# GQA branch: probability tiles and the PV output matmul regrouped so that both heads of a pair share one 512-column pass

A Trainium2 kernel in Tile, reviewed for correctness before it was run.

## The reference

~~~python
import math
import jax, jax.numpy as jnp
from jax import lax
import numpy as np
D_MODEL = 1024
BATCH = 1
SEQ = 1024
DEPTH = 2
MIX_WIDTH = D_MODEL
A_WIDTH = MIX_WIDTH // 2
B_WIDTH = MIX_WIDTH - A_WIDTH
A_HEADS = 4
A_V_HEAD = A_WIDTH // A_HEADS
A_QK_HEAD = A_V_HEAD // 2
B_HEAD = 64
B_Q_HEADS = B_WIDTH // B_HEAD
B_KV_HEADS = 2
B_REP = B_Q_HEADS // B_KV_HEADS
GRID_W = 64
ROPE_THETA = 10000.0
NUM_BUCKETS = 32
MAX_DISTANCE = 128
Q_BLOCK = 128
EPS = 1e-6
SPLIT_SIZES = [A_WIDTH, A_WIDTH, A_WIDTH, A_WIDTH,
               B_WIDTH, B_KV_HEADS * B_HEAD, B_KV_HEADS * B_HEAD, B_WIDTH]
IN_COLS = sum(SPLIT_SIZES)
SPLIT_POINTS = [int(v) for v in np.cumsum(SPLIT_SIZES)[:-1]]
kernel_name = "hymba_diffattn_gqa_axialrope_encoder"
def rms_norm(x, g):
    xf = x.astype(jnp.float32)
    y = xf * lax.rsqrt(jnp.mean(xf * xf, axis=-1, keepdims=True) + EPS)
    return (y * g.astype(jnp.float32)).astype(x.dtype)
def t5_bucket(rel):
    nb = NUM_BUCKETS // 2
    max_exact = nb // 2
    n = jnp.abs(rel)
    large = max_exact + (jnp.log(jnp.maximum(n, 1).astype(jnp.float32) / max_exact)
                         / math.log(MAX_DISTANCE / max_exact) * (nb - max_exact)).astype(jnp.int32)
    large = jnp.minimum(large, nb - 1)
    return jnp.where(rel > 0, nb, 0) + jnp.where(n < max_exact, n, large)
def axial_rope_angles(n):
    rows = n // GRID_W
    row = jnp.repeat(jnp.arange(rows, dtype=jnp.float32), GRID_W)
    col = jnp.tile(jnp.arange(GRID_W, dtype=jnp.float32), rows)
    axis_dim = B_HEAD // 2
    inv = ROPE_THETA ** (-jnp.arange(0, axis_dim, 2, dtype=jnp.float32) / axis_dim)
    ang = jnp.concatenate([row[:, None] * inv, col[:, None] * inv], axis=-1)
    return jnp.cos(ang), jnp.sin(ang)
def apply_rope(x, cos, sin):
    xf = x.astype(jnp.float32).reshape(*x.shape[:-1], -1, 2)
    x0, x1 = xf[..., 0], xf[..., 1]
    c = cos[None, :, None, :]
    s = sin[None, :, None, :]
    out = jnp.stack([x0 * c - x1 * s, x0 * s + x1 * c], axis=-1).reshape(x.shape)
    return out.astype(x.dtype)
def diff_attention(q, k, v, lam, rel_bias):
    bn, s_len, h, _, d = q.shape
    dv = v.shape[-1]
    nblk = s_len // Q_BLOCK
    q = q * (d ** -0.5)
    qb = q.reshape(bn, nblk, Q_BLOCK, h, 2, d).transpose(1, 4, 0, 3, 2, 5)
    kt = k.transpose(3, 0, 2, 1, 4)
    vt = v.transpose(0, 2, 1, 3)
    kpos = jnp.arange(s_len, dtype=jnp.int32)
    starts = jnp.arange(nblk, dtype=jnp.int32) * Q_BLOCK
    def block(args):
        qblk, start = args
        qpos = start + jnp.arange(Q_BLOCK, dtype=jnp.int32)
        bias = rel_bias[t5_bucket(kpos[None, :] - qpos[:, None])]
        bias = bias.astype(jnp.float32).transpose(2, 0, 1)
        sc = jnp.einsum('cbhqd,cbhkd->cbhqk', qblk, kt).astype(jnp.float32) + bias
        p = jax.nn.softmax(sc, axis=-1)
        a = p[0] - lam * p[1]
        return jnp.einsum('bhqk,bhkv->bhqv', a.astype(vt.dtype), vt)
    o = lax.map(block, (qb, starts))
    return o.transpose(1, 0, 3, 2, 4).reshape(bn, s_len, h, dv)
def gqa_attention(q, k, v):
    bn, s_len, _, d = q.shape
    nblk = s_len // Q_BLOCK
    q = q * (d ** -0.5)
    qb = q.reshape(bn, nblk, Q_BLOCK, B_KV_HEADS, B_REP, d).transpose(1, 0, 3, 4, 2, 5)
    kt = k.transpose(0, 2, 1, 3)
    vt = v.transpose(0, 2, 1, 3)
    def block(qblk):
        sc = jnp.einsum('bgrqd,bgkd->bgrqk', qblk, kt).astype(jnp.float32)
        p = jax.nn.softmax(sc, axis=-1).astype(vt.dtype)
        return jnp.einsum('bgrqk,bgkd->bgrqd', p, vt)
    o = lax.map(block, qb)
    return o.transpose(1, 0, 4, 2, 3, 5).reshape(bn, s_len, B_Q_HEADS * d)
def setup_inputs(seed: int = 0) -> dict:
    key = jax.random.key(seed)
    ks = jax.random.split(key, 10)
    f32 = jnp.float32
    x = jax.random.normal(ks[0], (BATCH, SEQ, D_MODEL), f32)
    rel_bias = 0.5 * jax.random.normal(ks[1], (NUM_BUCKETS, A_HEADS), f32)
    pre_norm_g = 1.0 + 0.05 * jax.random.normal(ks[2], (DEPTH, D_MODEL), f32)
    w_in = jax.random.normal(ks[3], (DEPTH, D_MODEL, IN_COLS), f32) * D_MODEL ** -0.5
    diff_lambda = 0.1 * jax.random.normal(ks[4], (DEPTH, 4, A_QK_HEAD), f32)
    diff_subln_g = 1.0 + 0.05 * jax.random.normal(ks[5], (DEPTH, A_V_HEAD), f32)
    q_norm_g = 1.0 + 0.05 * jax.random.normal(ks[6], (DEPTH, B_HEAD), f32)
    k_norm_g = 1.0 + 0.05 * jax.random.normal(ks[7], (DEPTH, B_HEAD), f32)
    w_out = jax.random.normal(ks[8], (DEPTH, MIX_WIDTH, D_MODEL), f32) * MIX_WIDTH ** -0.5
    post_norm_g = 1.0 + 0.05 * jax.random.normal(ks[9], (DEPTH, D_MODEL), f32)
    return {"x": x, "rel_bias": rel_bias, "pre_norm_g": pre_norm_g, "w_in": w_in,
            "diff_lambda": diff_lambda, "diff_subln_g": diff_subln_g,
            "q_norm_g": q_norm_g, "k_norm_g": k_norm_g, "w_out": w_out,
            "post_norm_g": post_norm_g}
def reference(x, rel_bias, pre_norm_g, w_in, diff_lambda, diff_subln_g, q_norm_g, k_norm_g,
              w_out, post_norm_g):
    bn, s_len, _ = x.shape
    cos, sin = axial_rope_angles(s_len)
    for l in range(DEPTH):
        h = rms_norm(x, pre_norm_g[l])
        proj = h @ w_in[l]
        aq, ak, av, ag, bq, bk, bv, bg = jnp.split(proj, SPLIT_POINTS, axis=-1)
        lam_init = 0.8 - 0.6 * math.exp(-0.3 * l)
        lp = diff_lambda[l].astype(jnp.float32)
        lam = jnp.exp(jnp.sum(lp[0] * lp[1])) - jnp.exp(jnp.sum(lp[2] * lp[3])) + lam_init
        oa = diff_attention(aq.reshape(bn, s_len, A_HEADS, 2, A_QK_HEAD),
                            ak.reshape(bn, s_len, A_HEADS, 2, A_QK_HEAD),
                            av.reshape(bn, s_len, A_HEADS, A_V_HEAD), lam, rel_bias)
        oa = rms_norm(oa, diff_subln_g[l]) * (1.0 - lam_init)
        ya = oa.reshape(bn, s_len, A_WIDTH) * jax.nn.silu(ag)
        q = apply_rope(rms_norm(bq.reshape(bn, s_len, B_Q_HEADS, B_HEAD), q_norm_g[l]), cos, sin)
        k = apply_rope(rms_norm(bk.reshape(bn, s_len, B_KV_HEADS, B_HEAD), k_norm_g[l]), cos, sin)
        ob = gqa_attention(q, k, bv.reshape(bn, s_len, B_KV_HEADS, B_HEAD))
        yb = ob * jax.nn.silu(bg)
        y = jnp.concatenate([ya, yb], axis=-1) @ w_out[l]
        x = x + rms_norm(y, post_norm_g[l])
    return x
_drawn_inputs = setup_inputs
def setup_inputs(seed=0):
    import zlib
    import numpy as np
    out = dict(_drawn_inputs(seed))
    spreads = {}
    factors = {'q_norm_g': 8.0, 'k_norm_g': 8.0}
    for name, (base, spread) in spreads.items():
        noise = np.random.default_rng([zlib.crc32(name.encode()), seed]).standard_normal(out[name].shape)
        drawn = base * np.exp(spread * noise) if base else spread * noise
        out[name] = __import__('jax').numpy.asarray(drawn.astype(out[name].dtype))
    for name, factor in factors.items():
        out[name] = (out[name] * factor).astype(out[name].dtype)
    return out
~~~

## The kernel before

This version passed the check below.

Parts that the change does not touch are left out, as marked.

~~~python
import math
from contextlib import ExitStack
import concourse.bass as bass
import concourse.tile as tile
from concourse import mybir
from concourse.masks import make_identity
from concourse._compat import with_exitstack
F32 = mybir.dt.float32
F32R = mybir.dt.float32r
AF = mybir.ActivationFunctionType
ALU = mybir.AluOpType
AX = mybir.AxisListType
PSUM = bass.MemoryType.PSUM
DRAM = bass.MemoryType.DRAM
P = 128
S = 1024
D = 1024
NT = 8
NK = 8
DEPTH = 2
EPS = 1e-6
AD = 4
BD = 2
CD = 1
PH = 1
ORD = ('tensor', 'vector', 'scalar', 'gpsimd')
YD = 2
LAG = 2
FILL = ((range(0, 3), range(3, 6), range(6, 8)), (range(0, 4), range(4, 8)))
DVE_OUT = (1, 3)
ENDING = (1, 2, 3, 4, 0, 5)
BIAS = 3
DUES = (0.5, 1.5)
QSIDE = lambda c: {0: c[:1], 1: c[1:]}
FD = 1
OUTORD = True
FT = 1
FQ = 6
WQL = (1, 4)
WQC = (3, 5, 7, 8)
LT = 6
# ... lines 42 to 44 left out
C_AQ, C_AK, C_AV, C_AG, C_BQ, C_BK, C_BG = 0, 512, 1024, 1536, 2048, 2560, 2816
@with_exitstack
def hybrid_encoder(ctx, tc, x, rel_bias, pre_norm_g, w_in, diff_lambda, diff_subln_g,
# ... lines 48 to 62 left out
    def pool(name, **kw):
        return ctx.enter_context(tc.tile_pool(name=name, **kw))
# ... lines 65 to 73 left out
    def h_tile(shape, dt=F32):
        return sb.tile(shape, dt, tag="h", name=nm("h"), bufs=10)
    def w_tile(shape, dt=F32R):
        return sb.tile(shape, dt, tag="w", name=nm("w"), bufs=8)
    def e_tile(shape=(P, 1024), dt=F32):
        return sb.tile(list(shape), dt, tag="e", name=nm("e"), bufs=6)
    def y_tile(shape=(P, D), dt=F32):
        return sb.tile(list(shape), dt, tag="y", name=nm("y"), bufs=8)
    def o_tile(shape=(P, 512)):
        return sb.tile(list(shape), F32, tag="o", name=nm("o"), bufs=2)
    def s_tile(n=1, tag="s", bufs=12):
        return sm.tile([P, n], F32, tag=f"{tag}{n}", name=nm("s"), bufs=bufs)
    def ps_s(shape=(P, 1024), dt=F32):
        return ps.tile(list(shape), dt, tag="S", name=nm("pS"), bufs=2)
    def ps_t(shape=(P, 512), dt=F32):
        return ps.tile(list(shape), dt, tag="T", name=nm("pT"), bufs=2)
    def ps_o():
        return ps.tile([P, 512], F32, tag="O", name=nm("pO"), bufs=2)
    def d_tile(shape, name):
        return dr.tile(shape, F32, tag=name, name=name)
# ... lines 94 to 99 left out
    identr = cst.tile([P, P], F32R, tag="identr", name="identr")
    dve.tensor_copy(identr, ident_w)
    ident = f(identr)
    mhalf = cst.tile([P, 16], F32, tag="mhalf", name="mhalf")
    gps.memset(mhalf, -0.5)
    x1_d = d_tile([S, D], "x1_d")
    def rpow(dst, src, scale, eps):
        n = src.shape[-1]
        dve.tensor_scalar(dst, src, scale, eps, ALU.mult, ALU.add)
        gps.tensor_tensor(dst, dst, mhalf[:, :n], ALU.pow)
    def split(hi, lo, src):
        act.copy(hi, src)
        dve.tensor_tensor(lo, src, f(hi), ALU.subtract)
# ... lines 113 to 123 left out
    def prenorm_b(t, ht, hT):
        c0 = (t % 4) * P
        for kh in range(2):
# ... lines 127 to 130 left out
            split(hT[0][kh][:, :, c0:c0 + P], hT[1][kh][:, :, c0:c0 + P], pT)
    def w_steps(src, c0, n=512, on_dve=()):
        his, los, loads, convs = [], [], [], []
        per = 2048 // n
        step = per // 2
        for k0 in range(0, NK, per):
            box, pair = [], []
            def load(q, k0=k0, box=box):
                if not box:
                    box.append(h_tile([P, per, n]))
                r0 = (k0 + q * step) * P
                nc.sync.dma_start(box[0][:, q * step:q * step + step, :],
                                  src[r0:r0 + step * P, c0:c0 + n].rearrange("(k p) c -> p k c", p=P))
            def conv(q, k0=k0, box=box, pair=pair):
                if not pair:
                    pair.extend(w_tile([P, per, n]) for _ in range(2))
# ... lines 147 to 156 left out
        return (his, los), loads, convs
    def load_w(src, c0, n=512, on_dve=()):
        w, loads, convs = w_steps(src, c0, n, on_dve)
        for fn, cv in zip(loads, convs):
            fn()
            cv()
        return w
    def mm3(dst, xh, xl, wh, wl, k):
        pe.matmul(dst, xh, wh, start=(k == 0), stop=False)
        pe.matmul(dst, xh, wl, start=False, stop=False)
        pe.matmul(dst, xl, wh, start=False, stop=(k == NK - 1))
    def mm_k(dst, hT, t, w, k):
        h, c0 = hT[t // 4], (t % 4) * P
        a, b = k // 4, k % 4
        mm3(dst, h[0][a][:, b, c0:c0 + P], h[1][a][:, b, c0:c0 + P], w[0][k], w[1][k], k)
    def mm_tok(dst, hT, t, w):
        for k in range(NK):
            mm_k(dst, hT, t, w, k)
    def mm_col(dst, h, w, cb):
        cs = slice(cb * P, cb * P + P)
        for k in range(NK):
# ... lines 178 to 180 left out
    def build_bias_rows():
# ... lines 182 to 184 left out
        parts = sm.tile([64, 4], F32R, tag="rbs", name="rbs")
# ... lines 186 to 213 left out
    def lambdas_of(l, dl):
        lam_init = 0.8 - 0.6 * math.exp(-0.3 * l)
        gsub = cst.tile([P, P], F32, tag="gsub", name=f"gsub{l}")
        neglam = cst.tile([P, 1], F32, tag="neglam", name=f"neglam{l}")
# ... lines 218 to 233 left out
    def load_gains(l):
        g = cst.tile([P, 2, 64], F32, tag="ng", name=f"ng{l}")
        gs = cst.tile([P, 2, 64], F32, tag="ngs", name=f"ngs{l}")
# ... lines 237 to 250 left out
    def layer(l, hT, ends, given):
# ... lines 252 to 262 left out
        def gate_post(t, gi, src):
# ... lines 264 to 267 left out
            if gi == 0:
                d4 = dst.rearrange("p (h c) -> p h c", c=P)
                g4 = gsub.rearrange("p (o c) -> p o c", o=1).broadcast_to([P, 4, P])
                dve.tensor_tensor(d4, d4, g4, ALU.mult)
        def rope_norm(src, t, nh, tab, eps, scale, dst):
            sq = e_tile((P, nh, 64))
            act.activation(sq, src, AF.Square)
# ... lines 275 to 288 left out
        def bkv_post(t, src):
            kv = src.rearrange("p (h c) -> p h c", c=64)
            kk = y_tile((P, 2, 64))
            scaled = rope_norm(kv[:, 0:2], t, 2, 2, EPS, 1.0 / 64, kk)
            sv = e_tile((P, 2, 2, 64), F32R)
            split(sv[:, :, 0, :], sv[:, :, 1, :], kv[:, 2:4])
            nc.sync.dma_start(bv_d[:, :, t, :], f(sv).rearrange("p h a c -> p h (a c)"))
            def rest():
# ... lines 297 to 299 left out
        def bkv_store(t, kk):
            def later():
                pk = ps_t((P, P))
                pe.transpose(pk, kk.rearrange("p h c -> p (h c)"), ident)
                sk = y_tile((P, 2, P), F32R)
                split(sk[:, 0, :], sk[:, 1, :], pk)
                for dup in range(2):
                    for kv in range(2):
                        nc.sync.dma_start(bk_d[dup * 64:dup * 64 + 64, kv, :, t * P:(t + 1) * P],
                                          f(sk)[kv * 64:kv * 64 + 64])
            return later
        def bq_post(t, src):
# ... lines 312 to 317 left out
        def bq_store(t, qq):
            pairs = qq.rearrange("p (i j) c -> p i (j c)", j=2)
            def later():
                sq_ = y_tile((P, 2, 4, P), F32R)
                pq = ps_t((P, 4, P))
                for i in range(4):
                    pe.transpose(pq[:, i, :], pairs[:, i, :], ident)
                split(sq_[:, 0], sq_[:, 1], pq)
                c0 = (t % 2) * P
                for hl in range(2):
                    for j in range(2):
                        dst = bq_d[:, hl * 64:hl * 64 + 64, t // 2, j * 256 + c0:j * 256 + c0 + P]
                        nc.sync.dma_start(dst.rearrange("h p c -> p h c"), f(sq_)[j * 64:j * 64 + 64, hl])
            return later
        def av_post(t, src):
# ... lines 333 to 338 left out
        def follow(n=512):
# ... lines 340 to 342 left out
            for _, fn in due:
                more = fn()
                if more:
                    queue.append((beat[0] + LAG, more))
        def tok_chunk(w, post, n=512, tiles=range(NT), side={}):
            for j, t in enumerate(tiles):
                pt = ps_o() if j % 2 else ps_s((P, 512))
                mm_tok(pt[:, :n], hT, t, w)
                more = post(t, pt[:, :n])
                follow(n)
                if more:
                    queue.append((beat[0], more))
                for fn in side.get(j, ()):
                    fn()
        def col_chunk(w, scale, store):
            for cb in range(4):
                pt = ps_s()
                for th in range(2):
                    mm_col(pt[:, th * 512:th * 512 + 512], hT[th], w, cb)
                    follow()
                hi = e_tile(dt=F32R)
                lo = e_tile(dt=F32R)
                act.activation(hi, pt, AF.Copy, scale=scale)
                dve.scalar_tensor_tensor(lo, pt, scale, f(hi), ALU.mult, ALU.subtract)
                store(cb, (f(hi), f(lo)))
        def store_q(h, parts):
            dst = aq_d[h].rearrange("d g (t x k) -> d (g t) x k", t=2, x=4)
            for i in range(2):
                for c in range(2):
                    nc.sync.dma_start(dst[:, :, 2 * i + c, :],
                                      parts[i][c * 64:c * 64 + 64].rearrange("d (t k) -> d t k", k=P))
        def store_k(h, parts):
            for i in range(2):
                nc.sync.dma_start(ak_d[h, i], parts[i])
        lo4, hi4 = range(4), range(4, 8)
        if l == 0:
            inorder[:] = [getattr(nc, n) for n in ORD0]
            xt = [None] * NT
            def load_x(t):
                xt[t] = y_tile()
# ... lines 383 to 386 left out
            load_x(1)
            raw = h_tile([P, NK, 256])
            hi, lo = w_tile([P, NK, 256]), w_tile([P, NK, 256])
            for k in (0, 4):
                nc.sync.dma_start(raw[:, k:k + 4, :], wl[k * P:k * P + 512, C_BK:C_BK + 256]
# ... lines 392 to 404 left out
            scale_of(1)
            w_kv = [[w[:, k, :] for k in range(NK)] for w in (hi, lo)]
            w_q, q_loads, q_convs = w_steps(wl, C_BQ, on_dve=(3,))
            for s in range(NT + 1):
# ... lines 409 to 412 left out
                if s == 0:
                    for k in range(0, NK, 2):
                        sl = slice(k, k + 2)
                        act.copy(hi[:, sl], raw[:, sl])
                        dve.tensor_tensor(lo[:, sl], raw[:, sl], f(hi[:, sl]), ALU.subtract)
                if s + 2 < NT:
                    scale_of(s + 2)
# ... lines 420 to 423 left out
                if 0 <= s - 1 < NT:
                    pt = ps_s((P, 512)) if s % 2 else ps_o()
                    mm_tok(pt[:, :256], hT, s - 1, w_kv)
                    outs[s - 1] = pt[:, :256]
# ... lines 428 to 444 left out
            def last_kv():
                lates[NT - 2] = fins[NT - 2]()
                return bkv_post(NT - 1, outs[NT - 1])
            queue.append((1, last_kv))
            for t in lates:
                queue.append((t - NT + LT, lates[t]))
            queue.append((5, lambda: lates[NT - 2]()))
            w_aq, loads, convs = w_steps(wl, C_AQ, on_dve=(1, 3))
            tok_chunk(w_q, bq_post, side={0: loads[:2], 1: convs[:1], 2: convs[1:2] + loads[2:], 4: convs[2:3],
                                          5: convs[3:]})
            for i, fn in enumerate(build_bias_rows()):
                queue.append((beat[0] + BIAS + i, fn))
        else:
            w_kv, w_q, q_convs, tables[0], gsub, neglam = given
            inorder[:] = [getattr(nc, n) for n in ORD2]
            ends[0]()
            ends[1]()
            queue.extend((i, fn) for i, fn in zip(DUES, ends[2:]))
            tok_chunk(w_kv, bkv_post, 256, lo4, side=QSIDE(q_convs))
            w_aq, loads, convs = w_steps(wl, C_AQ, on_dve=(1, 3))
# ... lines 465 to 470 left out
        inorder[:] = [nc.tensor]
        tok_chunk(load_w(wl, C_AG), lambda t, s: gate_post(t, 0, s))
        tok_chunk(load_w(wl, C_BG), lambda t, s: gate_post(t, 1, s))
        warm = s_tile()
        inorder[:] = [nc.scalar]
        act.activation(warm, neglam, AF.Exp)
        inorder[:] = [nc.tensor]
        w_av = load_w(wl, C_AV)
        tok_chunk(w_av, av_post, tiles=range(NT - 2))
        now = [0]
        trans, parts, later_q, fill = [], [], [], []
        def fill_av(t, cuts):
            box = []
            def part(ks):
                if not box:
                    box.append(ps_o())
                for k in ks:
                    mm_k(box[0], hT, t, w_av, k)
                if ks[-1] == NK - 1:
                    after(FD, lambda: av_post(t, box[0]))
            fill.extend(lambda ks=ks: part(ks) for ks in cuts)
        for t, cuts in zip((NT - 2, NT - 1), FILL):
            fill_av(t, cuts)
        def after(delay, fn, mid=False):
            later_q.append((now[0] + delay, mid, fn))
        def run_later(mid):
            due = [q for q in later_q if q[0] <= now[0] and q[1] == mid]
            later_q[:] = [q for q in later_q if q not in due]
            due = [q[2] for q in due]
            for fn in due:
                fn()
        def transpose_unit(e, aT, qi, pool_half):
            c0 = qi * P
            rest = []
            for kh in range(2):
                pT = ps_t((P, 4, P))
                for i in range(4):
                    k = kh * 4 + i
                    pe.transpose(pT[:, i, :], e[:, k * P:(k + 1) * P], ident)
                hi = aT[0][:, kh * 4:kh * 4 + 4, c0:c0 + P]
                lo = aT[1][:, kh * 4:kh * 4 + 4, c0:c0 + P]
                if kh == pool_half:
                    full = e[:, kh * 512:kh * 512 + 512].rearrange("p (k c) -> p k c", c=P)
                    act.copy(full, pT)
                    def fin(hi=hi, lo=lo, full=full):
                        gps.tensor_copy(hi, full)
                        gps.tensor_tensor(lo, full, f(hi), ALU.subtract)
                else:
                    act.copy(hi, pT)
                    def fin(hi=hi, lo=lo, pT=pT):
                        dve.tensor_tensor(lo, pT, f(hi), ALU.subtract)
                rest.append(fin)
            return rest
        def tick(item, nxt):
            rest = []
            if trans and trans[0][0] <= now[0]:
                rest = trans.pop(0)[1]()
            if item:
                item[0]()
            run_later(True)
            if nxt:
                nxt()
            if parts:
                parts.pop(0)()
            if fill:
                fill.pop(0)()
            if item:
                item[1]()
            for fn in rest:
                fn()
            run_later(False)
            now[0] += 1
        def a_items(q, K, T5, t, qi, aT, r0, out):
            bias = T5[:, 896 - P * t:896 - P * t + 1024]
            es = [None, None]
            sums = s_tile(2, "asum", 4)
            items = []
            for c in range(2):
                def scores(c=c, box=[]):
                    pS = ps_s()
                    for i in range(2):
                        x0 = qi * 512 + i * 256 + c * P
                        for kh in range(2):
                            n = slice(kh * 512, kh * 512 + 512)
                            pe.matmul(pS[:, n], q[:, x0:x0 + P], K[:, c, n], start=(i == 0), stop=(i == 1))
                    return pS
                def reduce(pS, c=c):
                    es[c] = e_tile()
                    m = s_tile()
                    dve.tensor_tensor_reduce(out=es[c], in0=pS, in1=bias, op0=ALU.add, op1=ALU.min,
                                             scale=1.0, scalar=3.0e38, accum_out=m)
                    return m
                def expo(pS, m, c=c):
                    act.activation(es[c], es[c], AF.Exp, bias=m, scale=-1.0, accum_out=sums[:, c:c + 1])
                    if c == 1:
                        after(CD, combine)
                items.append((scores, reduce, expo))
            def combine():
                rec = s_tile(2, "arec", 4)
                dve.reciprocal(rec, sums)
                cc = s_tile()
                dve.scalar_tensor_tensor(cc, sums[:, 0:1], neglam, rec[:, 1:2], ALU.mult, ALU.mult)
                dve.tensor_copy(r0[:, qi:qi + 1], rec[:, 0:1])
                a, b = es
                gps.tensor_scalar(b, b, cc, 0.0, ALU.mult, ALU.add)
                gps.tensor_tensor(a, a, b, ALU.add)
                def go():
                    return transpose_unit(a, aT, qi, None) + [lambda: parts.extend(out or [])]
                trans.append((now[0] + AD, go))
            return items
        def a_out(h, g, aT, r0):
            box = []
            def part(i):
                if i == 0:
                    box.append(ps_o())
                pO = box[0][:, 0:256]
                V = values[h]
                for k in (2 * i, 2 * i + 1):
                    pe.matmul(pO, V[:, 0, k, :], aT[0][:, k, :], start=(k == 0), stop=False)
                    pe.matmul(pO, V[:, 0, k, :], aT[1][:, k, :], start=False, stop=False)
                    pe.matmul(pO, V[:, 1, k, :], aT[0][:, k, :], start=False, stop=(k == NK - 1))
                if i == 3:
                    after(0, lambda: finish(box[0]))
            def finish(pO):
                oT = o_tile((P, 256))
                act.copy(oT, pO[:, 0:256])
                p4 = pO[:, 256:512].rearrange("p (q c) -> p q c", c=P)
                ms = s_tile(2, "oms", 3)
                yv = [ys[g * 2 + qi][:, h * P:(h + 1) * P] for qi in range(2)]
                def norm():
                    for qi in range(2):
                        pe.transpose(p4[:, qi, :], oT[:, qi * P:(qi + 1) * P], ident)
                    for qi in range(2):
                        act.activation(oT[:, :P], p4[:, qi, :], AF.Square, accum_out=ms[:, qi:qi + 1])
                    after(1, gate, True)
                def gate():
                    for qi in range(2):
                        dve.tensor_tensor(yv[qi], p4[:, qi, :], yv[qi], ALU.mult)
                    fr = s_tile(2, "ofr", 3)
                    gps.tensor_tensor(fr, r0, r0, ALU.mult)
                    gps.tensor_tensor(ms, ms, fr, ALU.mult)
                    gps.tensor_scalar(ms, ms, 1.0 / P, EPS, ALU.mult, ALU.add)
                    gps.tensor_tensor(ms, ms, mhalf[:, :2], ALU.pow)
                    gps.tensor_tensor(fr, ms, r0, ALU.mult)
                    for qi in range(2):
                        gps.tensor_scalar(yv[qi], yv[qi], fr[:, qi:qi + 1], 0.0, ALU.mult, ALU.add)
                after(1, norm)
            return [lambda i=i: part(i) for i in range(4)]
        def b_items(q, K, j, qi, bT, sr, out):
            es = []
            def scores():
                pS = ps_s()
                x0 = 1024 + j * 256 + qi * P
                for i in range(2):
                    for kh in range(2):
                        n = slice(kh * 512, kh * 512 + 512)
                        pe.matmul(pS[:, n], q[:, x0:x0 + P], K[:, i, n], start=(i == 0), stop=(i == 1))
                return pS
            def reduce(pS):
                m = s_tile()
                dve.tensor_reduce(out=m, in_=pS, axis=AX.X, op=ALU.max, negate=True)
                return m
            def expo(pS, m):
                e = e_tile()
                act.activation(e, pS, AF.Exp, bias=m, scale=1.0, accum_out=sr[:, j * 2 + qi:j * 2 + qi + 1])
                def go():
                    return transpose_unit(e, bT[j], qi, PH) + [lambda: parts.extend(out or [])]
                trans.append((now[0] + BD, go))
            return [(scores, reduce, expo)]
        def b_out(hp, g, BV, bT, sr):
            kv = hp // 2
            box, halves = [], []
            def part(j, i):
                if not halves:
                    halves.append(o_tile((P, 256)))
                if i == 0:
                    box.append(ps_o())
                pO = box[j][:, 0:256]
                for k in range(4 * i, 4 * i + 4):
                    pe.matmul(pO, BV[:, kv, k, :], bT[j][0][:, k, :], start=(k == 0), stop=False)
                    pe.matmul(pO, BV[:, kv, k, :], bT[j][1][:, k, :], start=False, stop=(k == NK - 1))
                if i == 1:
                    after(0, lambda: finish(j, box[j], halves[0]))
            def finish(j, pO, oT):
                mine = slice(j * 64, j * 64 + 64)
                other = slice(64 - j * 64, 128 - j * 64)
                act.copy(oT[mine], pO[other, 0:256])
                def add():
                    dve.tensor_tensor(oT[mine], oT[mine], pO[mine, 0:256], ALU.add)
                    if j == 1:
                        dve.reciprocal(sr, sr)
                        after(0, back)
                after(1, add, True)
                p4 = pO[:, 256:512].rearrange("p (q c) -> p q c", c=P)
                def back():
                    for qi in range(2):
                        pe.transpose(p4[:, qi, :], oT[:, qi * P:(qi + 1) * P], ident)
                    after(1, store, True)
                def store():
                    for qi in range(2):
                        for jj in range(2):
                            c0 = 512 + hp * P + jj * 64
                            yv = ys[g * 2 + qi][:, c0:c0 + 64]
                            dve.scalar_tensor_tensor(yv, p4[:, qi, jj * 64:jj * 64 + 64],
                                                     sr[:, jj * 2 + qi:jj * 2 + qi + 1], yv, ALU.mult, ALU.mult)
            return [[lambda j=j, i=i: part(j, i) for i in range(2)] for j in range(2)]
        def new_probs():
            return [w_tile([P, NK, 256]) for _ in range(2)]
        def load_q(h, g):
            q = h_tile([P, 1536], F32R)
            for half in range(2):
                nc.sync.dma_start(f(q)[half * 64:half * 64 + 64, :1024], aq_d[h, :, g, :])
            nc.sync.dma_start(f(q)[:, 1024:], bq_d[h, :, g, :])
            return q
        def load_ak(h):
            K = h_tile([P, 2, S], F32R)
            for i in range(2):
                nc.sync.dma_start(f(K)[i * 64:i * 64 + 64], ak_d[h, i].rearrange("(c p) t -> p c t", p=64))
            T5 = h_tile([P, 1920])
            rows_h = rep_d[h]
            nc.sync.dma_start(T5, bass.AP(tensor=rows_h.tensor, offset=rows_h.offset + 127,
                                          ap=[[2047, P], [1, 1920]]))
            return K, T5
        values = {}
        def load_av(h):
            values[h] = h_tile([P, 2, NT, P], F32R)
            nc.sync.dma_start(f(values[h]), av_d[h])
        def load_bk(kv):
            K = h_tile([P, 2, S], F32R)
            nc.sync.dma_start(f(K), bk_d[:, kv])
            return K
        w_half, half_loads, half_convs = w_steps(w_out[l], 0, on_dve=DVE_OUT)
        state = {"q": load_q(0, 0), "ak": load_ak(0), "bk": load_bk(0)}
        def all_items():
            for h in range(4):
                KA, T5 = state["ak"]
                if h:
                    load_av(h)
                if h == 0:
                    state["bv"] = h_tile([P, 2, NT, P], F32R)
                    nc.sync.dma_start(f(state["bv"]), bv_d)
                if h == 2:
                    state["bk"] = load_bk(1)
                BK, BV = state["bk"], state["bv"]
                for g in range(4):
                    q = state["q"]
                    if (h, g) != (3, 3):
                        state["q"] = load_q(h + (g + 1) // 4, (g + 1) % 4)
                    else:
                        for fn in half_loads:
                            fn()
                    if g == 0 and 0 < h < 3:
                        state["ak"] = load_ak(h + 1)
                    aT = new_probs()
                    bT = [None, None]
                    r0 = s_tile(2, "r0", 4)
                    sr = s_tile(4, "sr", 4)
                    a_parts = a_out(h, g, aT, r0)
                    b_parts = b_out(h, g, BV, bT, sr)
                    yield from a_items(q, KA, T5, g * 2, 0, aT, r0, None)
                    for j in range(2):
                        bT[j] = new_probs()
                        for qi in range(2):
                            if j and qi and not (h or g):
                                load_av(0)
                                state["ak"] = load_ak(1)
                            yield from b_items(q, BK, j, qi, bT, sr, b_parts[j] if qi else None)
                        if j == 0:
                            yield from a_items(q, KA, T5, g * 2 + 1, 1, aT, r0, a_parts)
        def y_transposed(t):
            both = h_tile([P, 2, NK, P], F32R)
            yT = [both[:, i] for i in range(2)]
            for kh in range(2):
                pT = ps_t((P, 4, P))
                for i in range(4):
                    k = kh * 4 + i
                    pe.transpose(pT[:, i, :], ys[t][:, k * P:(k + 1) * P], ident)
                sl = slice(kh * 4, kh * 4 + 4)
                split(yT[0][:, sl, :], yT[1][:, sl, :], pT)
            return yT
        inorder[:] = [getattr(nc, n) for n in ORD]
        stream = all_items()
        ahead = next(stream)
        held = ahead[0]()
        while ahead:
            cur, pS = ahead, held
            ahead = next(stream, None)
            got = []
            def reduce():
                got.append(cur[1](pS))
            def expo():
                cur[2](pS, got[0])
            def scores():
                got.append(ahead[0]())
            tick((reduce, expo), scores if ahead else None)
            held = got[1] if ahead else None
        yTs = []
        ending = half_convs + [lambda t=t: yTs.append(y_transposed(t)) for t in range(2)]
        step = 0
        while trans or parts or later_q:
            tick(None, None)
            for fn, at in zip(ending, ENDING):
                if at == step:
# ... lines 774 to 777 left out
        nc.sync.dma_start(g_post, bcast_row(post_norm_g[l:l + 1, :], D))
        if not last:
            g_pre = e_tile()
            nc.sync.dma_start(g_pre, bcast_row(pre_norm_g[l + 1:l + 2, :], D))
        def mm_out(dst, yT, w, cs=slice(0, 512)):
            for k in range(NK):
                mm3(dst, yT[0][:, k, :], yT[1][:, k, :], w[0][k][:, cs], w[1][k][:, cs], k)
        yn = [None] * NT
        ss = [[None] * NT for _ in range(2)]
        def out_half(nh, t, pY):
            if nh == 0:
                yn[t] = y_tile()
            j = o_tile()
            ss[nh][t] = s_tile(1, "oss", 12)
            act.activation(j, pY, AF.Square, accum_out=ss[nh][t])
            cols = slice(nh * 512, nh * 512 + 512)
            dve.tensor_tensor(yn[t][:, cols], pY, g_post[:, cols], ALU.mult)
        rs_post, rs_pre = [None] * NT, [None] * NT
        def post_scale(t):
            rs_post[t] = s_tile()
            dve.tensor_tensor(rs_post[t], ss[0][t], ss[1][t], ALU.add)
            rpow(rs_post[t], rs_post[t], 1.0 / D, EPS)
        def residual(t):
            rows = slice(t * P, (t + 1) * P)
            n = 512 if last and t == NT - 1 else D
            for c0 in range(0, D, n):
                cols = slice(c0, c0 + n)
                dve.scalar_tensor_tensor(yn[t][:, cols], yn[t][:, cols], rs_post[t], xts[t][:, cols],
                                         ALU.mult, ALU.add)
                nc.sync.dma_start((out[0] if last else x1_d)[rows, cols], yn[t][:, cols])
        def final_quarters(t):
            for b in range(2):
                cs = slice(b * 256, b * 256 + 256)
                cols = slice(512 + b * 256, 768 + b * 256)
                pY = ps_o()
                mm_out(pY[:, :256], yTs[t], w, cs)
                part = s_tile()
                act.activation(o_tile((P, 256)), pY[:, :256], AF.Square, accum_out=part)
                total = s_tile()
                dve.tensor_tensor(total, ss[b][t], part, ALU.add)
                ss[1][t] = total
                if b:
                    rpow(total, total, 1.0 / D, EPS)
                    rs_post[t] = total
                dve.tensor_tensor(yn[t][:, cols], pY[:, :256], g_post[:, cols], ALU.mult)
        def pre_scale(t):
            rs_pre[t] = row_scale(yn[t], xts[t])
# ... lines 825 to 829 left out
        for t in range(NT):
            if t + 2 < NT:
                yTs.append(y_transposed(t + 2))
            pY = ps_o()
            mm_out(pY, yTs[t], w)
            out_half(0, t, pY)
        w = load_w(w_out[l], 512)
        hN, xts, hooks, nxt = [], [None] * NT, {}, None
        if not last:
            n_kv, kv_loads, kv_convs = w_steps(w_in[l + 1], C_BK, 256)
            n_q, q_loads, q_convs = w_steps(w_in[l + 1], C_BQ, on_dve=(3,))
            for fn in kv_loads + q_loads[:2]:
                fn()
            box = []
            hooks = {0: kv_convs[:1], 1: kv_convs[1:] + [lambda: box.extend(load_tables(l + 1))],
                     2: q_convs[:1] + [lambda: box.append(load_gains(l + 1))],
                     3: q_convs[1:2] + [lambda: box.append(lambdas(l + 1))],
                     4: [lambda: box.append(box[3]()), lambda: fill_tables(box[0], box[1], box[2], 1, gps)],
                     5: [lambda: fill_tables(box[0], box[1], box[2], 0, gps)], 7: q_loads[2:]}
        everything = [nc.tensor, nc.vector, nc.scalar, nc.gpsimd]
        for t in range(NT):
            xts[t] = e_tile()
            nc.sync.dma_start(xts[t], (x[0] if l == 0 else x1_d)[t * P:(t + 1) * P, :])
            inorder[:] = everything if OUTORD else []
            if t >= 1:
                residual(t - 1)
            if not last:
                if t in (3, 7):
                    hN.append(new_h(t // 4))
                if t >= 2:
                    pre_normed(t - 2)
                if t >= 3:
                    pre_transposed(t - 3)
                if t >= 1:
                    pre_scale(t - 1)
            if last and t == NT - 1:
                final_quarters(t)
                break
# ... lines 868 to 873 left out
        if last:
            residual(NT - 1)
        else:
            nxt = n_kv, n_q, q_convs[2:], box[0], *box[4]
            def seventh():
                pre_normed(6)
                residual(7)
                pre_scale(7)
            ends = [lambda: pre_transposed(5), seventh, lambda: (pre_transposed(6), pre_normed(7))[:0],
                    lambda: pre_transposed(7)]
        inorder[:] = []
        return hN, nxt, ends
    hT = [new_h(0), new_h(1)]
    given, ends = None, []
    for l in range(DEPTH):
        hT, given, ends = layer(l, hT, ends, given)
def _constants():
# ... lines 891 to 900 left out
    tok = np.arange(S)
    ang = np.concatenate([(tok // 64).astype(np.float32)[:, None] * inv,
                          (tok % 64).astype(np.float32)[:, None] * inv], axis=1)
    cos, sin = np.cos(ang), np.sin(ang)
    c2 = np.repeat(cos, 2, axis=1)
# ... lines 906 to 908 left out
_INS = ['x', 'rel_bias', 'pre_norm_g', 'w_in', 'diff_lambda', 'diff_subln_g', 'q_norm_g', 'k_norm_g',
        'w_out', 'post_norm_g']
_OUTS = [((1, 1024, 1024), 'float32')]
def kernel(**inputs):
    import numpy as _np
    import concourse.bacc as _bacc
    import concourse.tile as _tile
    from concourse import mybir as _mybir
    from concourse.bass_utils import run_bass_kernel_spmd as _run
    nc = _bacc.Bacc("TRN2", target_bir_lowering=False, num_devices=1)
    onehot, rope = _constants()
    named = {name: _np.ascontiguousarray(inputs[name]) for name in _INS}
# ... lines 921 to 923 left out
    for name, a in named.items():
        arrays[f"in_{name}_dram"] = a
        args.append(nc.dram_tensor(f"in_{name}_dram", a.shape, _mybir.dt.from_np(a.dtype), kind="ExternalInput").ap())
    for i, (shape, dtype) in enumerate(_OUTS):
        dt = _mybir.dt.from_np(_np.dtype(dtype))
        args.append(nc.dram_tensor(f"out_{i}_dram", shape, dt, kind="ExternalOutput").ap())
# ... lines 930 to 935 left out
~~~

## The change

The grouped-query branch now computes P·V for both heads of a pair in one accumulation group of 512 columns instead of two groups of 256, so each load of the V weights serves twice as many moving columns. The transposed probabilities are kept as hi/lo tiles per key half, `[P, 4, 512]`, with the two heads and two query blocks side by side in the columns. `transpose_unit` takes its destinations directly, and `b_out` becomes four parts that use one PSUM bank, with a single finish/add/back/store chain.

~~~diff
--- before.py
+++ after.py
@@ -498,18 +498,16 @@
             later_q[:] = [q for q in later_q if q not in due]
             due = [q[2] for q in due]
             for fn in due:
                 fn()
-        def transpose_unit(e, aT, qi, pool_half):
-            c0 = qi * P
+        def transpose_unit(e, dst, pool_half):
             rest = []
             for kh in range(2):
                 pT = ps_t((P, 4, P))
                 for i in range(4):
                     k = kh * 4 + i
                     pe.transpose(pT[:, i, :], e[:, k * P:(k + 1) * P], ident)
-                hi = aT[0][:, kh * 4:kh * 4 + 4, c0:c0 + P]
-                lo = aT[1][:, kh * 4:kh * 4 + 4, c0:c0 + P]
+                hi, lo = dst[0][kh], dst[1][kh]
                 if kh == pool_half:
                     full = e[:, kh * 512:kh * 512 + 512].rearrange("p (k c) -> p k c", c=P)
                     act.copy(full, pT)
                     def fin(hi=hi, lo=lo, full=full):
@@ -574,9 +572,10 @@
                 a, b = es
                 gps.tensor_scalar(b, b, cc, 0.0, ALU.mult, ALU.add)
                 gps.tensor_tensor(a, a, b, ALU.add)
                 def go():
-                    return transpose_unit(a, aT, qi, None) + [lambda: parts.extend(out or [])]
+                    dst = [[t[:, kh * 4:kh * 4 + 4, qi * P:qi * P + P] for kh in range(2)] for t in aT]
+                    return transpose_unit(a, dst, None) + [lambda: parts.extend(out or [])]
                 trans.append((now[0] + AD, go))
             return items
         def a_out(h, g, aT, r0):
             box = []
@@ -633,36 +632,40 @@
             def expo(pS, m):
                 e = e_tile()
                 act.activation(e, pS, AF.Exp, bias=m, scale=1.0, accum_out=sr[:, j * 2 + qi:j * 2 + qi + 1])
                 def go():
-                    return transpose_unit(e, bT[j], qi, PH) + [lambda: parts.extend(out or [])]
+                    if not bT:
+                        bT.extend([w_tile([P, 4, 512]) for _ in range(2)] for _ in range(2))
+                    dst = [[bT[kh][i][:, :, j * 256 + qi * P:j * 256 + qi * P + P] for kh in range(2)] for i in range(2)]
+                    return transpose_unit(e, dst, PH) + [lambda: parts.extend(out or [])]
                 trans.append((now[0] + BD, go))
             return [(scores, reduce, expo)]
         def b_out(hp, g, BV, bT, sr):
             kv = hp // 2
-            box, halves = [], []
-            def part(j, i):
-                if not halves:
-                    halves.append(o_tile((P, 256)))
+            box = []
+            def part(i):
                 if i == 0:
                     box.append(ps_o())
-                pO = box[j][:, 0:256]
-                for k in range(4 * i, 4 * i + 4):
-                    pe.matmul(pO, BV[:, kv, k, :], bT[j][0][:, k, :], start=(k == 0), stop=False)
-                    pe.matmul(pO, BV[:, kv, k, :], bT[j][1][:, k, :], start=False, stop=(k == NK - 1))
-                if i == 1:
-                    after(0, lambda: finish(j, box[j], halves[0]))
-            def finish(j, pO, oT):
-                mine = slice(j * 64, j * 64 + 64)
-                other = slice(64 - j * 64, 128 - j * 64)
-                act.copy(oT[mine], pO[other, 0:256])
+                pO = box[0]
+                for k in range(2 * i, 2 * i + 2):
+                    hi, lo = bT[k // 4]
+                    pe.matmul(pO, BV[:, kv, k, :], hi[:, k % 4, :], start=(k == 0), stop=False)
+                    pe.matmul(pO, BV[:, kv, k, :], lo[:, k % 4, :], start=False, stop=(k == NK - 1))
+                if i == 3:
+                    after(0, lambda: finish(pO))
+            def finish(pO):
+                oT = o_tile((P, 256))
+                mine = [slice(j * 64, j * 64 + 64) for j in range(2)]
+                cols = [slice(j * 256, j * 256 + 256) for j in range(2)]
+                for j in range(2):
+                    act.copy(oT[mine[j]], pO[mine[1 - j], cols[j]])
                 def add():
-                    dve.tensor_tensor(oT[mine], oT[mine], pO[mine, 0:256], ALU.add)
-                    if j == 1:
-                        dve.reciprocal(sr, sr)
-                        after(0, back)
+                    for j in range(2):
+                        dve.tensor_tensor(oT[mine[j]], oT[mine[j]], pO[mine[j], cols[j]], ALU.add)
+                    dve.reciprocal(sr, sr)
+                    after(0, back)
                 after(1, add, True)
-                p4 = pO[:, 256:512].rearrange("p (q c) -> p q c", c=P)
+                p4 = pO[:, 0:256].rearrange("p (q c) -> p q c", c=P)
                 def back():
                     for qi in range(2):
                         pe.transpose(p4[:, qi, :], oT[:, qi * P:(qi + 1) * P], ident)
                     after(1, store, True)
@@ -672,9 +675,9 @@
                             c0 = 512 + hp * P + jj * 64
                             yv = ys[g * 2 + qi][:, c0:c0 + 64]
                             dve.scalar_tensor_tensor(yv, p4[:, qi, jj * 64:jj * 64 + 64],
                                                      sr[:, jj * 2 + qi:jj * 2 + qi + 1], yv, ALU.mult, ALU.mult)
-            return [[lambda j=j, i=i: part(j, i) for i in range(2)] for j in range(2)]
+            return [lambda i=i: part(i) for i in range(4)]
         def new_probs():
             return [w_tile([P, NK, 256]) for _ in range(2)]
         def load_q(h, g):
             q = h_tile([P, 1536], F32R)
@@ -721,21 +724,20 @@
                             fn()
                     if g == 0 and 0 < h < 3:
                         state["ak"] = load_ak(h + 1)
                     aT = new_probs()
-                    bT = [None, None]
+                    bT = []
                     r0 = s_tile(2, "r0", 4)
                     sr = s_tile(4, "sr", 4)
                     a_parts = a_out(h, g, aT, r0)
                     b_parts = b_out(h, g, BV, bT, sr)
                     yield from a_items(q, KA, T5, g * 2, 0, aT, r0, None)
                     for j in range(2):
-                        bT[j] = new_probs()
                         for qi in range(2):
                             if j and qi and not (h or g):
                                 load_av(0)
                                 state["ak"] = load_ak(1)
-                            yield from b_items(q, BK, j, qi, bT, sr, b_parts[j] if qi else None)
+                            yield from b_items(q, BK, j, qi, bT, sr, b_parts if j and qi else None)
                         if j == 0:
                             yield from a_items(q, KA, T5, g * 2 + 1, 1, aT, r0, a_parts)
         def y_transposed(t):
             both = h_tile([P, 2, NK, P], F32R)
~~~

## The check

The check is the build for the chip, then a run in the instruction-level simulator with its race detector on. The run must end, and the outputs must be finite and agree with the reference within bounds. The ways it can end:

A. it passes
B. a data race: two accesses to the same memory (SBUF, PSUM or DRAM) that nothing orders, a PSUM bank conflict among them
C. a semaphore race: a wait that different increments can meet, or an increment or clear that is not ordered with a wait and can change what the wait sees
D. deadlock or hang: instructions wait on each other for ever, whether the build finds the cycle, the simulator stops, or the run times out
E. NaN or inf turns up in an output or on the way
F. wrong values: finite, but they differ from the reference by more than the check allows
G. a read of memory that was never written or still holds another tile's data, or an access out of bounds
H. the build refuses the kernel: no space, an operand or instruction that the hardware rules do not allow, or a check of the builder such as low-precision accumulation
I. the chip stops the program with an error

## The review, before the run

**Layout and indices.** `dst[0][kh]` is `bT[kh][0]` (hi) and `dst[1][kh]` is `bT[kh][1]` (lo), which matches `hi, lo = bT[k // 4]`. Columns `j * 256 + qi * P` match `cols[j]`. All four b units finish writing before `b_parts` is queued with `j and qi`. Safe.

**finish/add/back.** `mine[1 - j]` equals the old `other`. `back` overwrites `pO[:, 0:256]` only after `add` has read both column halves, and Tile tracks that dependency. One `reciprocal(sr, sr)` per group, as before. Safe.

**PSUM.** The 512 fp32 columns fill one bank. The "O" tag (2 bufs) holds the a output for ticks 11–16 of a group and the b output for ticks 15–20; the next a output starts at 19. It fits. There is one accumulation group per bank, and the transposes come after it closes.

**Numerics.** The same products and hi/lo terms are used. Each column accumulates over k in the same order.

**Slots of tag "w" (8 bufs).** This is the doubtful place. A group emits eight items, with T its first tick. The FIFO `trans`, with `AD = 4`, `BD = 2`, `CD = 1`, pops b00 at T+4, a0 at T+6, b01 at T+7, b10 at T+8, a1 at T+10 and b11 at T+11. In the next group b00' comes at T+12, a0' at T+14 and b01' at T+15. The a parts run at T+11..T+14 and the b parts at T+15..T+18.

- Before: `bT[0]` lived T+4..T+10, aT T+6..T+14 and `bT[1]` T+8..T+16. The peak was exactly 8 tiles, at T+14 and T+16.
- Now all four b tiles are first written at T+4. The `bT[0]` pair lives until b part 1 (T+16) and the `bT[1]` pair until b part 3 (T+18).

Take group 0 (T=0). `w_av` is gone after the fill parts of ticks 0–4. At tick 12 B0 holds 4 slots, A0 holds 2 and 2 are free.

- At b00', `act.copy(hi, pT)` takes one free slot and the DVE lo takes the other.
- The Pool half's hi and lo (`gps.tensor_copy(hi, full)` and the subtract) must wait for A0, released by a part 3 on PE at tick 14.
- PE does reach that part, because the tick-12 pT tiles are drained without the Pool writes.
- Those two Pool tiles then take A0's slots. B0 and B1 now hold all 8.

At tick 14, a0' needs two slots for A1. Tiles of one tag are first written in code order, so A1 comes after B1's four. The next release is B0's first pair, after b part 1 on PE at tick 16. PE cannot get there:

- `ps_t` has `bufs=2`. Both are held by the tick-14 transposes, whose readers `act.copy(hi, pT)` wait for A1's slot. The tick-15 transposes of b01' need a pT and stand before b part 1 in PE order.
- `ps_s` has `bufs=2`. The scores emitted in tick 15 need the pS of item 14, whose `expo` sits on ACT behind the blocked copy.

`inorder[:] = [getattr(nc, n) for n in ORD]` names tensor, vector, scalar and gpsimd, so none of these engines should step around the blockage. The cycle is: ACT copy into A1 → w slot → PE b part 1 (tick 16) → PE transposes (tick 15) → pT slot → ACT copy into A1. It appears already in the second group.

The lazy `if not bT:` does not help. Slots are assigned at first write anyway, and that first write claims the tiles for all four units. The body of the `inorder` hook is not shown. If PE were free to reorder, or A1 could overtake B1's Pool tiles, the schedule could get through.

**Races, unwritten reads.** Tile derives the dependencies; every column of `bT` is written before `part` reads it. No suspicion.

Least trust: the "w" tag's eight slots against the longer life of `bT`.

A 9%, B 1%, C 1%, D 84%, E 0%, F 2%, G 1%, H 2%, I 0%

Forecast: D

## The result

The version deadlocked.

~~~text
DeadlockException: Deadlock detected!
Tile pT392_2748 (needed by I-2749, InstMatmult from kernel.py::57) is waiting for a slot of tag 'T' of pool 'ps' (bufs=2); all of that tag's slots are held by pT377_2700, pT378_2706.
Tile w333_2527 (needed by I-2705, InstTensorCopy from kernel.py::57) is waiting for a slot of tag 'w' of pool 'sb' (bufs=8); all of that tag's slots are held by w309_2432, w310_2433, w311_2434, w312_2435, w365_2651, w366_2652, w367_2653, w368_2654.
Tile h500_3257 (needed by I-3258, InstDMACopy from kernel.py::700) is waiting for a slot of tag 'h' of pool 'sb' (bufs=10); all of that tag's slots are held by h280_2322, h281_2325, h282_2327, h283_2329, h322_2486, h323_2488, h324_2491, h332_2523, h386_2739, h443_2998.
If the tiles on a line above must be live at the same time, raise bufs= for their tag or give some of them another tag.
  line 932, in kernel: with _tile.TileContext(nc) as tc:
~~~

## Why

**Lines at fault.** `bT.extend([w_tile([P, 4, 512]) for _ in range(2)] for _ in range(2))` makes all four probability tiles at a group's first b unit. `b_parts if j and qi else None` queues the only consumer after the last one. The tag keeps `bufs=8`.

**Tick count.** T is a group's first tick. The b units pop from `trans` at T+4, T+7, T+8 and T+11, and the a units at T+6 and T+10. The next group's b00 comes at T+12, its a0 at T+14 and its b01 at T+15. One part runs per tick: a parts at T+11..T+14, then b parts at T+15..T+18.

- Before the change, `bT[0]` was free by T+10 and `bT[1]` was not written until T+8. The peak was exactly 8 tiles.
- After it, four b tiles are held from T+4, one pair until b part 1 (T+16) and the other until part 3 (T+18). Two groups' b tiles fill the tag while the second group's aT is due.

**Matching the message.** Numbers in the message fit a tile taking one number and each instruction one.

- `h322_2486`, `h323_2488`, `h324_2491` have the spacing of `load_av(0)` followed by `load_ak(1)`, which run only when `not (h or g)`, in group 0.
- `h332_2523` plus three DMAs leads to `w333_2527`. That is `load_q` then `new_probs()`, so `w333_2527` is `aT[0]` of group 1.
- `w309_2432` to `w312_2435` are group 0's four b tiles. `w365_2651` to `w368_2654` are group 1's.
- `pT377_2700` and four transposes lead to I-2705, the `act.copy(hi, pT)` of group 1's a0 at tick 14.
- `h386_2739`, three DMAs, two w tiles and three small tiles lead to `pT392_2748`. That is b01 of group 1, at tick 15.

**The cycle, in code order.** Group 1's b tiles are first written by the tick-12 unit, before I-2705. They took the two free slots and, once a part 3 had run, group 0's aT slots.

I-2705 (tick 14) then waits for a w slot. The next release is group 0's b part 1 on PE, in tick 16. I-2749 (tick 15) stands before it on PE and waits for a T slot. Both T slots are held by tick-14 transposes, whose first readers are I-2705 and the copy after it, which writes the same aT tile; the DVE subtracts that also read them need what those copies write. So ACT waits for PE and PE waits for ACT.

The `h` line comes later in code (I-3258). Its holders include group 0's loads, still needed by instructions behind the stall. The diff does not touch that tag, so it reads as a consequence.

**Not involved.** The new `transpose_unit` signature, the column arithmetic, and the `finish`/`add`/`back` rewrite.

**Repair.** None is shown. The earlier per-head tiles, each consumed after its own head, are the only arrangement shown to pass.

To keep the 512-column pass, the smallest candidate is to pop two entries of `parts` per tick (not run). The a parts then run at T+11..T+12 and the b parts at T+13..T+14. Group 0's aT feeds group 1's Pool-half tiles, and b parts 0 and 1 at T+13 free the pair that aT needs at T+14. This counts tag `w` only.

`bufs=10` would also clear the count, since aT would inherit the old aT slots at T+14 (not run). But the h, w, e, y and o tags already total 80+64+24+32+4 = 204 KiB per partition, against about 208 KiB usable by the SBUF page. Another 16 KiB should not fit.

**Not settled.** The body of the `inorder` hook is not printed, so strict PE order is inferred from the message. Whether the numbers would come out right with enough slots was not run.

## On a chip

The kernel never reaches a chip, because the build stops at slot allocation. Were the same waits issued, ACT and PE would wait on each other for ever; this rests on the tool message and the code's order, and no chip run is shown.

## The review in hindsight

The review chose D and named the right cycle. The step that decided it was counting tile lifetimes in ticks across two groups: "Those two Pool tiles then take A0's slots. B0 and B1 now hold all 8." It then placed b part 1 in tick 16, behind the tick-15 transposes. The tool's holders of tag `w` are exactly those eight tiles, and the waiters on its `T` and `w` lines are the b01 transpose and the aT copy in the second group, as forecast.

One supporting bullet is neither confirmed nor contradicted by the message: "`ps_s` has `bufs=2`. The scores emitted in tick 15 need the pS of item 14". Tag S is not listed. Those scores follow the blocked transposes in code, so the bullet was not needed for the cycle. The caveat about the unseen `inorder` hook was fair, and the message now supports in-order PE.

## What to carry to other kernels

When a change merges two consumers into one, recount the lifetimes of what they read: the tiles are held from the first producer to the later, single consumer. Tabulate first write and last read per tile over two consecutive trips, and compare with `bufs`, above all where the old peak was already exact. Then check whether the releasing instruction stands behind one that needs the blocked engine, for instance through a two-slot PSUM tag. Making `tile()` lazy does not help, because the slot is taken at the first write anyway.
